# A change to a kernel

A Trainium2 kernel in Tile. Each change is traced through the code before it is run; then its result is given, and at the end why.

## The inputs

From the reference program:

~~~python
D_MODEL = 1024
BATCH = 1
SEQ = 512
DEPTH = 1
CHUNK = 64
CONV_CH = D_MODEL
CONV_WIDTH = 31
SG_WIDTH = D_MODEL
SG_HEADS = 8
SG_HEAD_DIM = SG_WIDTH // SG_HEADS
SG_BLOCK = 128
N_GROUPS = 4
EXPERTS_PER_GROUP = 8
N_EXPERTS = N_GROUPS * EXPERTS_PER_GROUP
TOP_K = 2
D_EXPERT = D_MODEL // 2
EXPERT_BLOCK = 256
IN_COLS = 2 * CONV_CH + 2 * SG_WIDTH + 2 * D_MODEL
EPS = 1e-6
DEPTH_2 = 2
N_META = 16
MIX_WIDTH = D_MODEL
ATTN_WIDTH = MIX_WIDTH // 2
CONV_WIDTH_2 = MIX_WIDTH - ATTN_WIDTH
HEAD_DIM = 64
N_Q_HEADS = ATTN_WIDTH // HEAD_DIM
N_KV_HEADS = 2
GROUP = N_Q_HEADS // N_KV_HEADS
KV_WIDTH = N_KV_HEADS * HEAD_DIM
CONV_GROUPS = 8
CONV_K = 3
WINDOW = 128
BLOCK = 128
LEAD_PAD = BLOCK - N_META
ROPE_THETA = 500000.0
ROT_DIM = HEAD_DIM // 4
D_FF = 4 * D_MODEL
IN_WIDTH = ATTN_WIDTH + 2 * KV_WIDTH + 3 * CONV_WIDTH_2
_drawn_inputs = setup_inputs
def setup_inputs(seed=0):
    out = dict(first_inputs(seed))
    for name, value in second_inputs(seed + 1).items():
        if name != "x":
            out[name + "_2"] = value
    return out
def setup_inputs(seed=0):
    import zlib
    import numpy as np
    out = dict(_drawn_inputs(seed))
    spreads = {}
    factors = {'sg_ln_g': 8.712,
     'b_sg': 18.482,
     'b_router_group': 50.854,
     'b_router_expert': 31.675,
     'sinks_2': 8.0,
     'conv_b': 3.312,
     'conv_ln_g': 5.864,
     'conv_ln_b': 6.898,
     'b_conv_out': 2.813,
     'sg_ln_b': 23.046,
     'b_sg_out': 3.339,
     'b_out': 3.79,
     'norm_ffn_g': 5.009}
    for name, (base, spread) in spreads.items():
        noise = np.random.default_rng([zlib.crc32(name.encode()), seed]).standard_normal(out[name].shape)
        drawn = base * np.exp(spread * noise) if base else spread * noise
        out[name] = __import__('jax').numpy.asarray(drawn.astype(out[name].dtype))
    for name, factor in factors.items():
        out[name] = (out[name] * factor).astype(out[name].dtype)
    return out
~~~

## The kernel

This version passes the check below. Parts that the changes do not touch are left out, as marked.

~~~python
from collections import deque
from contextlib import ExitStack
import numpy as np
import concourse.bacc as _bacc
import concourse.bass as bass
import concourse.tile as tile
from concourse import mybir
from concourse.bass import ds
from concourse.bass_utils import run_bass_kernel_spmd
F32 = mybir.dt.float32
F32R = mybir.dt.float32r
BF16 = mybir.dt.bfloat16
# ... lines 13 to 15 left out
AX = mybir.AxisListType
PSUM = bass.MemoryType.PSUM
D = 1024
KC = 8
T = 512
# ... lines 21 to 23 left out
UNIT = 1024
NE = 32
NSTAT = 2
NHEAVY = 6
KEY = 1024
NLIGHT = 8
EARLY = 3
# ... lines 31 to 39 stand in the diff
CKS = 39
PARTS = 5
COMB = 18
CWAIT = 3
GWAIT = 2
# ... lines 45 to 51 stand in the diff
        "end": (4, 8, 10, 15, 18, 21, 1, 4, 5),
    },
    {
        "conv": (7, 14, 15, 15, 24, 24, 1, 4, 5), "mlp": (4, 8, 11, 11, 18, 20, 1, 4, 5),
# ... lines 56 to 58 left out
SLOTS = (
    {
        "norm": 40, "rows": 49, "rest": 50, "keys": 54, "q0": 59, "q1": 59, "vrows": 61, "q2": 65, "q3": 70,
# ... lines 62 to 84 left out
        self.at, n = {}, 0
# ... lines 86 to 90 left out
    ("g_mix", 8), ("b_a1", 8), ("b_a2", 8), ("b_u", 8), ("b_ga", 8), ("b_gb", 8),
    ("conv_b", 8), ("cln_g", 8), ("cln_b", 8), ("b_co", 8), ("b_so", 8), ("b_out", 8),
    ("g_ffn", 8), ("g_fin", 8), ("g_sg", 8), ("conv_w", 8 * TAPS),
# ... lines 94 to 100 stand in the diff
    def __init__(self, nc, raw, parts, ahead):
        self.nc, self.raw, self.parts, self.ahead = nc, raw, parts, ahead
        self.todo, self.ready, self.split = deque(), deque(), 0
        self.late, self.loaded, self.lag = deque(), deque(), False
        self.n, self.spare = 0, {}
    def plan(self, *sources):
        self.todo.extend((s, True) for s in sources)
    def plan_raw(self, *sources):
        self.todo.extend((s, False) for s in sources)
# ... lines 110 to 116 left out
        hi = self.parts.tile([128, UNIT], F32R, tag="whi", name="whi")
        lo = self.parts.tile([128, UNIT], F32R, tag="wlo", name="wlo")
# ... lines 119 to 128 left out
    def begin(self, n, parts):
        src, m = [self.todo.popleft()[0] for _ in range(n)], UNIT // parts
        w = [self.raw.tile([128, UNIT], F32, tag="raw", name="raw") for _ in range(n)]
        for _ in range(n):
            self.ready.append((self.parts.tile([128, UNIT], F32R, tag="whi", name="whi"),
                               self.parts.tile([128, UNIT], F32R, tag="wlo", name="wlo")))
            self.split += 1
        pieces = [(i, slice(j * m, j * m + m)) for j in range(parts) for i in range(n)]
        self.cuts = deque((w[i], self.ready[i], s) for i, s in pieces)
        return [lambda i=i, s=s: self.nc.sync.dma_start(w[i][:, s], src[i][:, s]) for i, s in pieces]
    def cut(self, n):
        for _ in range(n):
            w, (hi, lo), s = self.cuts.popleft()
            self.nc.scalar.activation(hi[:, s], w[:, s], AF.Copy)
            self.nc.vector.tensor_tensor(lo[:, s], w[:, s], hi[:, s].bitcast(F32), op=ALU.subtract)
    def load(self, n):
        while self.todo and len(self.loaded) < n:
            src, cut = self.todo.popleft()
# ... lines 147 to 158 stand in the diff
        if u[1] is not None:
            self.split -= 1
        return u
    def prefetch(self, n):
        while (self.todo or self.loaded) and (not self.ready or self.split < n and len(self.ready) - self.split < 6):
            self._emit()
class Kernel:
    def __init__(self, tc, a, dbg=None):
        self.tc, self.nc, self.a, self.dbg = tc, tc.nc, a, dbg or {}
        self.bg = deque()
# ... lines 169 to 173 left out
        self.nc.vector.tensor_tensor(lo, src, hi.bitcast(F32), op=ALU.subtract)
    def mm3(self, out, whi, wlo, xhi, xlo, first, last):
        mm = self.nc.tensor.matmul
        mm(out, whi, xhi, start=first, stop=False)
        mm(out, whi, xlo, start=False, stop=False)
        mm(out, wlo, xhi, start=False, stop=last)
    def dense(self, ps, x, w=None, ks=range(KC)):
# ... lines 181 to 184 left out
    def mm3x(self, out, shi, slo, whi, wlo, first, last):
        mm = self.nc.tensor.matmul
        mm(out, shi, whi, start=first, stop=False)
        mm(out, shi, wlo, start=False, stop=False)
        mm(out, slo, whi, start=False, stop=last)
# ... lines 190 to 211 left out
        self.nc.tensor.matmul(ps, self.ones, diag, start=True, stop=True)
    def consts(self, pool):
# ... lines 214 to 216 left out
        self.ones = pool.tile([128, 128], F32, name="ones")
# ... lines 218 to 231 left out
    def cst(self, name, n=None):
        o, w = CS.at[name]
        return self.cs[:, o:o + (n or w)]
    def col(self, name, i):
        o, _ = C1.at[name]
        return self.c1[:, o + i:o + i + 1]
    TT = [(i * 128, 128) for i in range(NT)]
    def chunk(self, name, dt=F32):
        return self.ck.tile([128, T], dt, tag="ck", bufs=CKS, name=name)
    def bank(self, name, shape=(128, T)):
        return self.ps.tile(list(shape), F32, tag="bank", bufs=8, name=name)
    def block1(self, x1):
        nc, tc, a, ws = self.nc, self.tc, self.a, self.ws
        chunk, bank, col = self.chunk, self.bank, self.col
        tt, ts, stt, act = nc.vector.tensor_tensor, nc.vector.tensor_scalar, nc.vector.scalar_tensor_tensor, nc.scalar.activation
        mm = nc.tensor.matmul
        bg, lanes, due, state = deque(), deque(), [], {"credit": 0.0}
# ... lines 249 to 270 left out
        held = []
# ... lines 272 to 279 left out
        def later(steps, f):
            due.append([steps, f])
# ... lines 282 to 287 left out
        def products(ps, x, ahead=4):
# ... lines 289 to 295 left out
        with ExitStack() as es:
            rp = es.enter_context(tc.tile_pool(name="rp1", bufs=1, side="right", reuse_waits="tile"))
# ... lines 298 to 338 left out
                act(rp.tile([128, 1], F32, name="early"), self.eps, AF.Sigmoid)
# ... lines 340 to 465 left out
                            return bass.AP(tensor=a["rows"].tensor, offset=a["rows"].offset + i * D + h * T, ap=[[0, n], [1, T]])
# ... lines 467 to 513 left out
            def sg_bias():
                for h in range(2):
                    pw = bank("pw")
# ... lines 517 to 519 left out
            def sg_rows(i):
                pw = bank("pw")
# ... lines 522 to 545 left out
            def head(h):
# ... lines 547 to 589 left out
            def conv_out(c, p):
                stt(ga[c], p, col("b_co", c), ga[c], op0=ALU.add, op1=ALU.mult)
                tt(mixb[c], mixb[c], ga[c], op=ALU.add)
                mix.append((chunk("mh", F32R), chunk("ml", F32R)))
                self.split(*mix[c], mixb[c])
            p = [bank("p") for _ in range(3)]
# ... lines 596 to 600 left out
                conv_out(c, p[c])
        return mix
    def mixed(self, x1, mix, rp, rt):
# ... lines 604 to 609 stand in the diff
            nc.sync.dma_start(x[c], self.a["xT"][c])
        acc, hg = self.chunk("acc"), [None] * KC
        tok = rt.tile([128, NT, D], F32, name="tok")
        pl = [self.bank("pl") for _ in range(NT)]
        def tokens(c):
# ... lines 615 to 617 left out
            p = self.bank("pt")
# ... lines 619 to 621 left out
        early = [self.bank("p") for _ in range(2)]
# ... lines 623 to 643 left out
                nc.scalar.activation(rp.tile([128, 1], F32, name="warm"), self.eps, AF.Sqrt)
        tokens(KC - 1)
        return acc, tok, pl
    def warm(self, n, bank=None):
        p = (bank or self.bank)("warm")
        for _ in range(n):
            self.nc.tensor.matmul(p.rearrange("p (a b) -> p a b", a=4), self.ones_b,
                                  self.ones_b[:, None, :].to_broadcast([128, 4, 128]), start=True, stop=True)
    def router(self, acc, tok, pl, rp):
        nc, a = self.nc, self.a
        V, tt = nc.vector, nc.vector.tensor_tensor
        def new(name, *shape, dt=F32, pool=None):
            return (pool or rp).tile([128] + list(shape), dt, name=name)
        def keep(name, *shape, dt=F32):
            return new(name, *shape, dt=dt, pool=self.cp)
        def first(name, vals, m, iota, n):
            e = new(name + "_e", NT, n)
            tt(e, vals, m[:, :, None].to_broadcast([128, NT, n]), op=ALU.is_equal)
            io = iota[:, None, :].to_broadcast([128, NT, n])
            tt(e, e, io, op=ALU.mult)
            i = new(name + "_i", NT)
            V.tensor_reduce(i, e, op=ALU.min, axis=AX.X)
# ... lines 666 to 674 stand in the diff
        for t in range(NT):
            V.scalar_tensor_tensor(L[:, t], pl[t][:, :n], r[:, t:t + 1], br, op0=ALU.mult, op1=ALU.add)
        hh, hl = [[None] * 2 for _ in range(NT)], [[None] * 2 for _ in range(NT)]
        for h in range(2):
            for t in range(NT):
                hh[t][h] = self.chunk("hh", F32R)
                nc.scalar.activation(hh[t][h], tok[:, t, h * 512:h * 512 + 512], AF.Copy, scale=r[:, t:t + 1])
        self.hh, self.hl = hh, hl
        def lower(h):
            for t in range(NT):
                hl[t][h] = self.chunk("hl", F32R)
# ... lines 686 to 689 left out
        V.tensor_reduce(gm, gl, op=ALU.max, axis=AX.X)
# ... lines 691 to 695 left out
        e8 = new("e8", NT, 8)
        V.tensor_reduce(e8, m4.rearrange("p t g e -> p t e g"), op=ALU.add, axis=AX.X)
        v1, v2 = new("v1", NT), new("v2", NT)
        V.tensor_reduce(v1, e8, op=ALU.max, axis=AX.X)
        o1 = first("e1", e8, v1, self.cst("e8"), 8)
        V.scalar_tensor_tensor(e8, o1, -3.0e38, e8, op0=ALU.mult, op1=ALU.add)
        V.tensor_reduce(v2, e8, op=ALU.max, axis=AX.X)
        o2 = first("e2", e8, v2, self.cst("e8"), 8)
        A = []
# ... lines 705 to 708 left out
        A = [t.rearrange("p t g e -> p t (g e)") for t in A]
        As, Ab = new("As", NT, NE), new("Ab", NT, NE, dt=BF16)
        tt(Ab, A[0], A[1], op=ALU.add)
        tt(As, A[0], A[1], op=ALU.add)
# ... lines 713 to 722 left out
        cum, cnt = new("cum", NT, NE), new("cnt", NE)
        V.tensor_copy(cum, pk[:, :NT * NE].rearrange("p (t e) -> p t e", e=NE))
        self.rw = rw = keep("rw", NT, 64)
        V.scalar_tensor_tensor(rw[:, :, 0:NE], cum, 1.0, As, op0=ALU.add, op1=ALU.mult)
# ... lines 727 to 735 stand in the diff
            nc.scalar.activation(gd, gd, AF.Exp)
            nc.scalar.activation(ex, ex, AF.Exp)
            tt(gd[:, :, 0:1], gd[:, :, 0:1], gd[:, :, 1:2], op=ALU.add)
            tt(gd[:, :, 2:3], gd[:, :, 2:3], gd[:, :, 3:4], op=ALU.add)
            gs = new("gs", NT)
            tt(gs[:, :, None], gd[:, :, 0:1], gd[:, :, 2:3], op=ALU.add)
            V.scalar_tensor_tensor(w[0], ex, 1.0, gs, op0=ALU.add, op1=ALU.mult)
            V.reciprocal(w[0], w[0])
            tt(w[1], ex, w[0], op=ALU.mult)
            tt(tw, A[0], w[0][:, :, None].to_broadcast([128, NT, NE]), op=ALU.mult)
# ... lines 746 to 770 stand in the diff
                nc.tensor.transpose(pq[:64, t * 128:(t + 1) * 128], rw[:, t], self.ident)
            rwT = self.chunk("rwT")
            nc.scalar.activation(rwT[:64], pq[:64], AF.Copy)
            self.rwT = rwT
        def placed():
            pp = self.bank("pp")
            for t in range(NT):
                nc.tensor.matmul(pp[:, t * 64:(t + 1) * 64], self.rwT[:64, t * 128:(t + 1) * 128], perm[:64],
# ... lines 779 to 783 left out
        def keys():
# ... lines 785 to 787 left out
            V.scalar_tensor_tensor(junk, cnt, 1.0, self.cst("eye32"), op0=ALU.mult, op1=ALU.mult, accum_out=cc)
            tt(kc, cum, pk_[:, None, :].to_broadcast([128, NT, NE]), op=ALU.add)
            for i in range(2):
                tt(tw, A[i], kc, op=ALU.mult)
                k = keep(f"key{i}", NT)
                V.tensor_reduce(k, tw, op=ALU.add, axis=AX.X)
                self.key.append(k)
            for i in range(2):
                kd.append(self.chunk("kd"))
                self.diag(kd[i], self.key[i], self.TT)
        def keys_rows(i):
            pb, kb = self.bank("pb"), self.chunk("keyb")
# ... lines 800 to 807 stand in the diff
            over, self.nov, self.oov = new("over", NE), keep("nov", NE), keep("oov", NE)
            tt(over, pn[:, :NE], self.cst("cap"), op=ALU.subtract)
            V.tensor_scalar(self.nov, over, 0.0, None, op0=ALU.is_gt)
            for i in range(1, 4):
                V.scalar_tensor_tensor(self.nov, over, float(128 * i), self.nov, op0=ALU.is_gt, op1=ALU.add)
            self.ntot = keep("ntot", 1, dt=I32)
            with nc.allow_low_precision(reason="a small count"):
                V.tensor_reduce(self.ntot, self.nov, op=ALU.add, axis=AX.X)
        def starts(i):
            g = self.chunk("gt").rearrange("p (a b) -> p a b", b=NE)
            tt(g, self.cst("iota32")[:, None, :].to_broadcast([128, 16, NE]),
               self.cst("iota32")[:, i * 16:i * 16 + 16, None].to_broadcast([128, 16, NE]), op=ALU.is_lt)
            tt(g, g, self.nov[:, None, :].to_broadcast([128, 16, NE]), op=ALU.mult)
            V.tensor_reduce(self.oov[:, i * 16:i * 16 + 16], g, op=ALU.add, axis=AX.X)
# ... lines 822 to 853 stand in the diff
                        out.append(due.pop(0))
                due = [("down", g, b, k) for k in range(4)]
        return out + due
    def expert_units(self):
        we, nc = self.a["we"], self.nc
        state = {}
        def src(p, j):
            def get():
                if p < NSTAT:
                    return we[p, j]
                if p not in state:
                    state[p] = nc.sync.value_load(self.eoi[0:1, p:p + 1], min_val=0, max_val=NE - 1)
# ... lines 866 to 880 stand in the diff
        P = []
# ... lines 882 to 894 stand in the diff
    def gather(self, g, *cs):
        blocks, P = self.groups[g], self.onehot[g]
        n = 128 * len(blocks)
        pg = [self.bank("pg") for _ in cs]
        for s, src in enumerate((self.hh, self.hl)):
            for p, c in zip(pg, cs):
                for t in range(NT):
                    self.nc.tensor.matmul(p[:, :n], src[t][c // 4][:, (c % 4) * 128:(c % 4) * 128 + 128],
                                          P[t], start=s == t == 0, stop=s == 1 and t == NT - 1)
        for p, c in zip(pg, cs):
            self.nc.scalar.activation(self.gathered(g, c), p[:, :n], AF.Copy)
    def gathered(self, g, c):
        n = 128 * len(self.groups[g])
        k = T // n
        return self.xg[g][c // k][:, c % k * n:c % k * n + n]
    def experts(self, x1, rp, rest):
        nc, ws = self.nc, self.ws
# ... lines 912 to 928 stand in the diff
        acc = {}
# ... lines 930 to 945 stand in the diff
            V.tensor_copy(us, acc["gu"][1])
            return gs, us
        def hidden(g, b, gs, us):
            pt = [self.bank("gT"), self.bank("uT")]
            for src, dst in zip((gs, us), pt):
                for f in range(4):
                    s = slice(f * 128, f * 128 + 128)
                    nc.tensor.transpose(dst[:, s], src[:, s], self.ident)
            h = hs[g, b] = self.chunk("hs")
            nc.scalar.activation(h, pt[0], AF.Silu)
            V.tensor_tensor(h, h, pt[1], op=ALU.mult)
# ... lines 957 to 985 stand in the diff
            else:
                both = [rp.tile([128, UNIT], F32R, tag="y", bufs=6, name="y") for _ in range(2)]
            for h in range(2):
                yh, yl = (t[:, h * T:h * T + T] for t in both)
                nc.scalar.activation(yh, py[h], AF.Copy, scale=wc)
                V.scalar_tensor_tensor(yl, py[h], wc, yh.bitcast(F32), op0=ALU.mult, op1=ALU.subtract)
                ys.append((yh, yl))
            return ys, pt
        def combine(batch, c, bank=self.bank):
            pc = bank("pc")
            last = len(batch) - 1
# ... lines 997 to 1002 left out
        class Spread:
            def __init__(self):
                self.pieces, self.left, self.credit = deque(), 1, 0.0
            def put(self, pieces, slots, wait):
                self.pieces.extend(pieces)
                self.left, self.credit, self.wait = slots, 0.0, wait
            def slot(self, n=1):
                if self.pieces:
                    self.left -= n
                    self.wait -= n
                    if self.wait < 0:
                        self.credit += n * len(self.pieces) / max(self.left + n, 1)
                        self.run(int(self.credit + 1e-6))
            def run(self, n):
                for _ in range(min(n, len(self.pieces))):
                    self.credit -= 1
                    self.pieces.popleft()()
        gathers, combines = Spread(), Spread()
        def slot(n=1):
            gathers.slot(n)
            combines.slot(n)
        def later(batch):
# ... lines 1025 to 1057 stand in the diff
                    ahead = steps.index(("gu", g + 1, 0, 0)) - i
                    gathers.put([lambda g=g, c=c: self.gather(g + 1, c) for c in range(KC)]
                                + [lambda g=g: setup_weights(g + 1)], ahead - 1, GWAIT if g else 0)
# ... lines 1061 to 1071 stand in the diff
        tt, ts, stt = V.tensor_tensor, V.tensor_scalar, V.scalar_tensor_tensor
        ctr = rp.tile([128, 1], F32, name="ctr")
        V.memset(ctr, 0.0)
        n = nc.values_load(self.ntot[0:1, 0:1], min_val=0, max_val=NE + 16)
        with tc.For_i(0, n, 1):
            def new(name, *shape, dt=F32):
                return rp.tile([128] + list(shape), dt, name=name)
            d, m, kk = new("od", NE), new("om", NE), new("ok", NE)
            ts(d, self.oov, ctr, -1.0, op0=ALU.subtract, op1=ALU.mult)
            tt(m, self.nov, d, op=ALU.is_gt)
            stt(m, d, 0.0, m, op0=ALU.is_ge, op1=ALU.mult)
            stt(kk, self.cst("iota32"), float(KEY), self.cst("cap"), op0=ALU.mult, op1=ALU.add)
            stt(kk, d, 128.0, kk, op0=ALU.mult, op1=ALU.add)
            key, ef, ei = new("okey", 1), new("oef", 1), new("oei", 1, dt=I32)
            stt(kk, kk, 1.0, m, op0=ALU.mult, op1=ALU.mult, accum_out=key)
            stt(m, m, 1.0, self.eo, op0=ALU.mult, op1=ALU.mult, accum_out=ef)
            V.tensor_copy(ei, ef)
            ts(ctr, ctr, 1.0, None, op0=ALU.add)
            e = nc.sync.value_load(ei[0:1, 0:1], min_val=0, max_val=NE - 1)
            io = self.chunk("oio")[:, :128]
            ts(io, self.cst("iota128"), key, None, op0=ALU.add)
            P, Pw, Pt = self.chunk("oP"), self.chunk("oPw"), self.chunk("oPt")
            for t in range(NT):
                s = slice(t * 128, t * 128 + 128)
                k0, k1 = (self.key[i][:, t:t + 1] for i in range(2))
                w0, w1 = (self.wts[i][:, t:t + 1] for i in range(2))
                ts(P[:, s], io, k0, None, op0=ALU.is_equal)
                stt(P[:, s], io, k1, P[:, s], op0=ALU.is_equal, op1=ALU.add)
                ts(Pw[:, s], io, k0, w0, op0=ALU.is_equal, op1=ALU.mult)
                ts(Pt[:, s], io, k1, w1, op0=ALU.is_equal, op1=ALU.mult)
            tt(Pw, Pw, Pt, op=ALU.add)
            pw = self.bank("pw")
            for t in range(NT):
                mm(pw[:, 0:1], Pw[:, t * 128:t * 128 + 128], self.ones[:, 0:1], start=t == 0, stop=t == NT - 1)
            wc = new("owc", 1)
            V.tensor_copy(wc, pw[:, 0:1])
            xs = []
            for q in range(2):
                p = self.bank("pg")
                for j in range(4):
                    o = p[:, j * 128:j * 128 + 128]
                    for t in range(NT):
                        for i, src in enumerate((self.hh, self.hl)):
                            mm(o, src[t][q][:, j * 128:j * 128 + 128].bitcast(F32), P[:, t * 128:t * 128 + 128],
                               start=t + i == 0, stop=t + i == NT)
                xs.append(self.chunk("ox"))
                V.tensor_copy(xs[q], p)
            pgu = [self.bank("gate"), self.bank("up")]
            def weights(j, h):
                w = self.chunk("ow")
                nc.sync.dma_start(w, self.a["we"][ds(e, 1), j].rearrange("o p n -> (o p) n")[:, h * 512:h * 512 + 512])
                return w
            for j in range(8):
                for h in range(2):
                    c = 2 * (j // 2) + h
                    mm(pgu[j % 2], xs[c // 4][:, (c % 4) * 128:(c % 4) * 128 + 128], weights(j, h),
                       start=c == 0, stop=c == KC - 1)
            gus, pT = [], []
            for i in range(2):
                gus.append(self.chunk("ogu"))
                V.tensor_copy(gus[i], pgu[i])
                pT.append(self.bank("oT"))
                for f in range(4):
                    mm(pT[i][:, f * 128:f * 128 + 128], gus[i][:, f * 128:f * 128 + 128], self.ident, start=True, stop=True)
            hid = self.chunk("oh")
            nc.scalar.activation(hid, pT[0], AF.Silu)
            tt(hid, hid, pT[1], op=ALU.mult)
            py = [self.bank("y0"), self.bank("y1")]
            for k in range(4):
                for h in range(2):
                    mm(py[h], hid[:, k * 128:k * 128 + 128], weights(8 + k, h), start=k == 0, stop=k == 3)
            base = new("obase", 1)
            ts(base, self.cst("pid"), key, None, op0=ALU.add)
            PT = self.chunk("oPT")
            ts(PT, self.keyb[0], base, None, op0=ALU.is_equal)
            stt(PT, self.keyb[1], base, PT, op0=ALU.is_equal, op1=ALU.add)
            ys = [self.chunk("oy") for _ in range(2)]
            for h in range(2):
                ts(ys[h], py[h], wc, None, op0=ALU.mult)
            for c in range(KC):
                pc = self.bank("pc")
                mm(pc, ys[c // 4][:, (c % 4) * 128:(c % 4) * 128 + 128], PT, start=True, stop=True)
                tt(x1[c], x1[c], pc, op=ALU.add)
    NM = 16
    N2 = 528
    MID = 272
# ... lines 1158 to 1160 left out
    def pair(self, name):
        return self.p2.tile([128, 2, 512], F32, tag="mm", bufs=3, name=name)
# ... lines 1163 to 1175 left out
    def products(self, units, outs, x, hook=None, order=range(KC)):
        mm = self.nc.tensor.matmul
# ... lines 1178 to 1185 left out
    def parts(self, ps, meta):
# ... lines 1187 to 1190 left out
    def dense2(self, x, meta=True, hook=None):
        u, ps = self.ws.get(), self.pair("p")
        self.products([u], [self.parts(ps, meta)], x, hook)
        return self.whole(ps, meta)
    class Maker:
        def __init__(self, order, *stages):
            self.order, self.stages, self.n = list(order), stages, 0
        def step(self):
# ... lines 1199 to 1206 left out
    def leave(self, x, meta, evac, chain, make, at):
        us, ps = [self.ws.get(2) for _ in range(3)], [self.pair("p") for _ in range(3)]
# ... lines 1209 to 1227 left out
    def enter(self, x, meta, chain, makers, evac, at, order=range(KC)):
        us, ps = [self.ws.get(2 - i) for i in range(3)], [self.pair("p") for _ in range(3)]
# ... lines 1230 to 1248 left out
    class Chain:
        def __init__(self, k, mean, meta, cols=None):
            self.k, self.mean, self.meta, self.cols = k, mean, meta, cols
            self.acc = [k.c2.tile([128, k.MID], F32, tag="acc", bufs=4, name="acc") for _ in range(2)]
# ... lines 1253 to 1308 left out
                t = k.c2.tile([128, 4], F32, tag="pw", bufs=4, name="pw")
# ... lines 1310 to 1320 left out
                t = [k.c2.tile([128, 4], F32, tag="pw", bufs=4, name="pw") for _ in range(2)]
# ... lines 1322 to 1330 left out
        o, _ = C2.at[name]
# ... lines 1332 to 1339 left out
    def block2(self, h, left, out):
        nc, a = self.nc, self.a
        V = nc.vector
        tt, ts, stt = V.tensor_tensor, V.tensor_scalar, V.scalar_tensor_tensor
# ... lines 1344 to 1361 left out
        of, op = C1.at["g_fin"][0], C2.at["pre"][0]
# ... lines 1363 to 1397 left out
        us, ps = [self.ws.get(2 - i) for i in range(3)], [self.pair("p") for _ in range(3)]
        self.products(us, [self.parts(p, True) for p in ps], aa, first)
        early = []
# ... lines 1401 to 1439 left out
        for l in range(2):
# ... lines 1441 to 1559 left out
            def tile(t):
                u = Tile()
                u.nq, u.q0 = 128, NM + t * 128
                u.k0 = 0 if t == 0 else u.q0 - 128
                u.ncol = 144 if t == 0 else 256
                u.m0 = 256 - u.ncol
                own = vtok[:, t * 128:t * 128 + 128]
                if t == 0:
                    u.blocks = [(0, NM, vmeta), (NM, 128, own)]
                else:
                    u.blocks = [(0, 128, vtok[:, t * 128 - 128:t * 128]), (128, 128, own)]
                return u
# ... lines 1572 to 1692 left out
            sq, hid, ff = Chain(mean, meta), [], []
            early = []
# ... lines 1695 to 1698 left out
            pw = None
            for qt in range(4):
# ... lines 1701 to 1707 left out
                else:
                    hid = []
# ... lines 1710 to 1717 left out
                for c in range(KC if qt < 3 else 5):
# ... lines 1719 to 1727 left out
                    if qt == 2 and c == 0:
                        pw = sq.powers()
# ... lines 1730 to 1737 left out
            if last:
                def put(make):
                    def out_(hf):
                        order, normed, plus = make(hf)
# ... lines 1742 to 1752 left out
            else:
                aa, early = [None] * KC, []
# ... lines 1755 to 1775 left out
def rope_consts():
    d = np.arange(128) % 64
    pos = np.arange(528, dtype=np.float32)
    inv = np.power(np.float32(500000.0), -np.arange(0, 16, 2, dtype=np.float32) / np.float32(16)).astype(np.float32)
    ang = (pos[None, :] * inv[d % 8][:, None]).astype(np.float32).astype(np.float64)
    on = (d < 16)[:, None]
# ... lines 1782 to 1789 left out
    ok = np.where(j < 128, j > q, j - 128 <= q)
    return tab, rot, np.where(ok, 0.0, -1.0e30).astype(np.float32)
def shape_consts():
    p, rows = np.arange(128), lambda v: np.broadcast_to(np.asarray(v), (128, len(v)))
    e = np.arange(NE)
    v = {
        "ident": p[:, None] == p, "tri": p[:, None] < p, "ii": p[:, None] % 64 == np.arange(64),
        "eye32": p[:, None] % 32 == e,
        "iota64": rows(np.arange(64)), "iota128": rows(p), "iota32": rows(e),
        "g4": rows(np.arange(4) - 4), "e8": rows(np.arange(8) - 8),
# ... lines 1800 to 1806 stand in the diff
    f = lambda n: np.asarray(i[n], dtype=np.float32)
    w_in, b_in = f("w_in")[0], f("b_in")[0]
    blocks = [w_in[:, j * D:(j + 1) * D] for j in range(6)]
    bb = [b_in[j * D:(j + 1) * D] for j in range(6)]
    cols = lambda v: v.reshape(-1, 128).T
    o = {}
    o["xT"] = np.ascontiguousarray(f("x")[0].T.reshape(KC, 128, T))
# ... lines 1814 to 1853 left out
        c2.append(np.concatenate([v[n] for n in C2.at], axis=1))
# ... lines 1855 to 1865 left out
def body(tc, a):
    nc = tc.nc
    with ExitStack() as es:
# ... lines 1869 to 1871 left out
        parts = es.enter_context(tc.tile_pool(name="parts", bufs=PARTS))
        es.enter_context(tc.manual_schedule())
        k.consts(cp)
        k.ws = Stream(nc, raw, parts, 3)
        k.ws.plan(*[a["w1"][i] for i in range(a["w1"].shape[0])])
        k.expert_units()
        k.ws.plan(*[a["w2"][i] for i in range(a["w2"].shape[0])])
# ... lines 1879 to 1883 left out
        with ExitStack() as e1:
            k.ck = e1.enter_context(tc.tile_pool(name="ck", bufs=1))
            k.ps = e1.enter_context(tc.tile_pool(name="ps", bufs=1, space=PSUM))
            mix = k.block1(x2)
# ... lines 1888 to 1893 stand in the diff
                    left = k.experts(x2, rp, rest)
        k.c2 = es.enter_context(tc.tile_pool(name="c2", bufs=1, reuse_waits="tile"))
        k.p2 = es.enter_context(tc.tile_pool(name="p2", bufs=1, space=PSUM, reuse_waits="tile"))
        k.block2(h, left, a["out"])
def kernel(**inputs):
    arrays = pack(inputs)
    nc = _bacc.Bacc("TRN2", target_bir_lowering=False, num_devices=1)
    a = {n: nc.dram_tensor(f"in_{n}", v.shape, F32, kind="ExternalInput").ap() for n, v in arrays.items()}
    a["out"] = nc.dram_tensor("out_0", [KC, 128, T], F32, kind="ExternalOutput").ap()
# ... lines 1903 to 1906 left out
~~~

## The check

Each version is built for the chip and then run in the instruction-level simulator with its race detector on. The run must end, and the outputs must be finite and agree with the reference within bounds. A version can fail by a data race, a semaphore race, a deadlock, NaN or inf, wrong values, a read of memory that it has not written, or a refusal by the build. The simulator fills memory that was never written with NaN and refuses most reads of bytes that still belong to an earlier tile. Tile gives a tile its slot at its first write; tiles of one tag take their slots in the order in which the code first writes them, while other ready work may be reordered; a deadlock over slots is found when the kernel is built.

## Change 1, to the kernel above

~~~diff
--- before.py
+++ after.py
@@ -31,9 +31,12 @@
 STEP = 0.66
 LATE = 2
 LOAD = 5
+NCH = 6
 EXTRA = 6
 RING = 18
 TAIL = 8
+AHEAD = 0
+OVER = 3
 RST = 10
 POS = (1, 3, 4)
 RAW = 8
@@ -45,7 +48,7 @@
 FIRST = 4
 NFIN = 2
 SQL = 3
-ORDER = ("QH", "LH", "QH", "LH", "QH", "LH", "QL")
+ORDER = ("MH",) * 6 + ("MM",)
 TURNS = (
     {
         "conv": (4, 12, 15, 16, 24, 24, 2, 4, 8), "mlp": (6, 10, 12, 15, 14, 24, 1, 4, 6),
@@ -94,7 +97,7 @@
 ])
 CS = Cols([
     ("ident", 128), ("tri", 128), ("ii", 64), ("eye32", 32), ("iota64", 64), ("iota128", 128), ("iota32", 32),
-    ("g4", 4), ("e8", 8), ("sort", 32), ("cap", 32), ("off", 1), ("pid", 1), ("p64", 1), ("p32", 1),
+    ("g4", 4), ("e8", 8), ("sort", 32), ("cap", 32), ("off", 1), ("pid", 1), ("p64", 1), ("p3", 1),
 ])
 C2 = Cols([("pre", 8), ("post", 8), ("mpre", 8), ("mpost", 8), ("ag", 4), ("cg", 4), ("cw", 12)])
 class Stream:
@@ -147,12 +150,18 @@
             new = self.spare.get(self.n)
             w = new() if new else self.raw.tile([128, UNIT], F32, tag="raw", name="raw")
             self.n += 1
-            self.nc.sync.dma_start(w, src() if callable(src) else src)
+            s = src() if callable(src) else src
+            if isinstance(w, list):
+                for i, t in enumerate(w):
+                    self.nc.sync.dma_start(t, s[:, i * T:i * T + T])
+            else:
+                self.nc.sync.dma_start(w, s)
             self.loaded.append((w, cut))
     def take(self):
         if not self.ready:
             self._emit()
-        return self.ready.popleft()[0]
+        w = self.ready.popleft()[0]
+        return w if isinstance(w, list) else [w[:, :T], w[:, T:]]
     def get(self, ahead=None):
         self.prefetch(1 + (self.ahead if ahead is None else ahead))
         u = self.ready.popleft()
@@ -604,6 +613,8 @@
         nc = self.nc
         wr = rp.tile([128, KC, 4 + NE], F32, name="wr")
         nc.sync.dma_start(wr, self.a["wr"])
+        self.br, br = rp.tile([128, 4 + NE], F32, name="br"), self.a["br"]
+        nc.sync.dma_start(self.br, bass.AP(tensor=br.tensor, offset=br.offset, ap=[[0, 128], [1, 4 + NE]]))
         x = []
         for c in range(KC):
             x.append(self.chunk("x0"))
@@ -666,9 +677,7 @@
             o = new(name + "_o", NT, n)
             tt(o, io, i[:, :, None].to_broadcast([128, NT, n]), op=ALU.is_equal)
             return o
-        n = 4 + NE
-        br = new("br", n)
-        nc.sync.dma_start(br, bass.AP(tensor=a["br"].tensor, offset=a["br"].offset, ap=[[0, 128], [1, n]]))
+        n, br = 4 + NE, self.br
         pr, r = self.bank("pr"), new("r", NT)
         self.rstd_cols(pr, r, self.TT, acc, self.mean[:, :1])
         L = new("L", NT, n)
@@ -727,9 +736,8 @@
         V.tensor_scalar(rw[:, :, 0:NE], rw[:, :, 0:NE], -1.0, None, op0=ALU.add)
         V.tensor_copy(cnt, pn[:, :NE])
         tw, junk = new("tw", NT, NE), new("junk", NE)
-        pos, perm = new("pos", NE), new("perm", 64)
+        pos, perm, pc = new("pos", NE), new("perm", 64), new("pc", 1)
         w = self.wts = [keep("w1", NT), keep("w2", NT)]
-        gt = [self.chunk("gt") for _ in range(2)]
         def weights():
             ex = new("ex", NT)
             tt(ex, v2, v1, op=ALU.subtract)
@@ -746,25 +754,25 @@
             tt(rw[:, :, NE:], A[1], w[1][:, :, None].to_broadcast([128, NT, NE]), op=ALU.mult)
             tt(rw[:, :, NE:], rw[:, :, NE:], tw, op=ALU.add)
         def order():
-            ck = new("ck", NE)
+            ck, own = new("ck", NE), new("own", 1)
             V.scalar_tensor_tensor(ck, cnt, float(NE), self.cst("sort"), op0=ALU.mult, op1=ALU.add)
-            for i in range(2):
-                g = gt[i].rearrange("p (a b) -> p a b", b=NE)
-                tt(g, ck[:, None, :].to_broadcast([128, 16, NE]),
-                   ck[:, i * 16:i * 16 + 16, None].to_broadcast([128, 16, NE]), op=ALU.is_gt)
-                V.tensor_reduce(pos[:, i * 16:i * 16 + 16], g, op=ALU.add, axis=AX.X)
-            pc = new("pc", 1)
-            V.scalar_tensor_tensor(junk, pos, 1.0, self.cst("eye32"), op0=ALU.mult, op1=ALU.mult, accum_out=pc)
-            V.tensor_scalar(pc, pc, self.cst("off"), None, op0=ALU.add)
-            V.tensor_scalar(perm, self.cst("iota64"), pc, None, op0=ALU.is_equal)
+            V.scalar_tensor_tensor(junk, ck, 1.0, self.cst("eye32"), op0=ALU.mult, op1=ALU.mult, accum_out=own)
+            V.scalar_tensor_tensor(junk, ck, own, self.ones[:, :NE], op0=ALU.is_gt, op1=ALU.mult, accum_out=pc)
+            po = new("po_", 1)
+            V.tensor_scalar(po, pc, self.cst("off"), None, op0=ALU.add)
+            V.tensor_scalar(perm, self.cst("iota64"), po, None, op0=ALU.is_equal)
         def order_pe():
-            weights()
             po = self.bank("po")
             nc.tensor.matmul(po[:, :NE], self.cst("pid")[:NE].to_broadcast([NE, 128]), perm[:NE, :NE],
                              start=True, stop=True)
+            nc.tensor.matmul(po[:, NE:2 * NE], pc[:NE].to_broadcast([NE, 128]), self.cst("eye32")[:NE],
+                             start=True, stop=True)
+            return po
+        def order_end(po):
             self.eo, self.eoi = keep("eo", NE), keep("eoi", NE, dt=I32)
             V.tensor_copy(self.eoi, po[:, :NE])
             V.tensor_copy(self.eo, po[:, :NE])
+            V.tensor_copy(pos, po[:, NE:2 * NE])
         def rows():
             pq = self.bank("pq")
             for t in range(NT):
@@ -800,8 +808,6 @@
             nc.tensor.matmul(pb, self.ones, kd[i], start=True, stop=True)
             nc.scalar.activation(kb, pb, AF.Copy)
             self.keyb.append(kb)
-        def pause():
-            pass
         def overs():
             pn = self.bank("pn")
             nc.tensor.matmul(pn[:, :NE], cc[:NE].to_broadcast([NE, 128]), perm[:NE, :NE], start=True, stop=True)
@@ -822,32 +828,35 @@
         def begin():
             self.xg, self.onehot = {}, {}
             self.setup(0)
-            self.warm(8)
+            self.warm(12)
+            order()
             lower(0)
+            self.gather(0, 0, 1, 2, 3)
+            po = order_pe()
             lower(1)
-            self.gather(0, 0, 1, 2, 3)
-            order()
+            order_end(po)
             self.gather(0, 4, 5)
             self.gather(0, 6, 7)
-        return begin, [order_pe, rows, placed, keys, pause, pause, lambda: keys_rows(0), lambda: keys_rows(1), overs, lambda: starts(0), lambda: starts(1)]
+        return begin, ([weights, rows, placed, keys], [lambda: keys_rows(0), lambda: keys_rows(1)],
+                       [overs, lambda: starts(0), lambda: starts(1)])
     @staticmethod
     def places():
         o = NSTAT + NHEAVY
         left = {
-            "H": [[p] for p in range(NSTAT, o)],
-            "L": [[p, p + 1] for p in range(o, o + NLIGHT, 2)],
-            "Q": [list(range(p, p + 4)) for p in range(o + NLIGHT, NE, 4)],
+            "H": [[(p, 0, 128)] for p in range(NSTAT, o)],
+            "M": [[(p, 0, 64), (p + NLIGHT, 64, 32), (p + 2 * NLIGHT, 96, 32)] for p in range(o, o + NLIGHT)],
         }
-        groups = [[list(range(NSTAT))]]
+        groups = [[[(p, 64 * p, 64) for p in range(NSTAT)]]]
         for pair in ORDER:
             groups.append([left[x].pop(0) for x in pair])
         assert not any(left.values())
         return groups
     @staticmethod
     def steps(groups):
-        out, due = [], []
+        out = [("gu", 0, 0, i) for i in range(8)] + [("down", 0, 0, k) for k in range(4)]
+        due = []
         for g, blocks in enumerate(groups):
-            for b in range(len(blocks)):
+            for b in range(len(blocks) if g else 0):
                 for i in range(8):
                     out.append(("gu", g, b, i))
                     while due and i >= FIRST + (7 - FIRST) * (4 - len(due)) // 4:
@@ -866,15 +875,22 @@
                 return we[ds(state[p], 1), j].rearrange("o p n -> (o p) n")
             return get
         groups = self.groups = self.places()
-        for kind, g, b, j in self.steps(groups):
-            self.ws.plan_raw(*[src(p, j + 8 * (kind == "down")) for p in groups[g][b]])
-        first = self.a["w1"].shape[0] - 2
+        steps = [[src(p, j + 8 * (kind == "down")) for p, _, _ in groups[g][b]] for kind, g, b, j in self.steps(groups)]
+        head, steps = sum(steps[:12], []), steps[12:]
+        self.ws.plan_raw(*head[16:], *head[NCH:16], *head[:NCH])
+        for units in steps:
+            self.ws.plan_raw(*units)
+        first, n = self.a["w1"].shape[0] - 2, len(head)
         for e in range(12 * NE - TAIL):
-            i = e if e < RING else (e - EXTRA) % RING
-            if e in range(RING, RING + EXTRA) or i < RAW:
-                continue
-            tag = ("whi", "wlo")[(i - RAW) % 2]
-            self.ws.spare[first + e] = lambda tag=tag: self.ws.parts.tile([128, UNIT], F32, tag=tag, name="ew")
+            i = (e - n - EXTRA) % RING if e >= n + EXTRA else (e + RING - RAW) % RING if e < RING else None
+            if i is not None and i < RING - RAW:
+                tag = ("whi", "wlo")[i % 2]
+                self.ws.spare[first + e] = lambda tag=tag: self.ws.parts.tile([128, UNIT], F32, tag=tag, name="ew")
+        for e in range(RING, n):
+            self.ws.spare[first + e] = lambda: [self.chunk("cw") for _ in range(2)]
+    def preload(self):
+        u = [self.ws.take() for _ in range(12 * NSTAT)]
+        self.head = deque(u[-NCH:] + u[8:-NCH] + u[:8])
     def setup(self, g):
         blocks, table = self.groups[g], self.rwp if g else self.rw
         nb = len(blocks)
@@ -882,13 +898,16 @@
         for i in range(2):
             pt = self.chunk("P", F32R)[:, :2 * nb * 128].rearrange("p (t n) -> p t n", t=2)
             for b, ps in enumerate(blocks):
-                n = len(ps)
-                m = 128 // n
-                io = self.cst("iota128", m)
-                self.nc.vector.tensor_tensor(
-                    pt[:, :, b * 128:b * 128 + 128].rearrange("p t (q j) -> p t q j", q=n),
-                    io[:, None, None, :].to_broadcast([128, 2, n, m]),
-                    table[:, 2 * i:2 * i + 2, ps[0]:ps[0] + n, None].to_broadcast([128, 2, n, m]), op=ALU.is_equal)
+                for m in sorted({m for _, _, m in ps}):
+                    own = [(p, o) for p, o, n in ps if n == m]
+                    n, p, o = len(own), own[0][0], b * 128 + own[0][1]
+                    step = own[1][0] - p if n > 1 else 1
+                    io = self.cst("iota128", m)
+                    self.nc.vector.tensor_tensor(
+                        pt[:, :, o:o + n * m].rearrange("p t (q j) -> p t q j", q=n),
+                        io[:, None, None, :].to_broadcast([128, 2, n, m]),
+                        table[:, 2 * i:2 * i + 2, p:p + (n - 1) * step + 1:step, None].to_broadcast([128, 2, n, m]),
+                        op=ALU.is_equal)
             P += [pt[:, 0], pt[:, 1]]
         self.xg[g] = [self.chunk("xg") for _ in range(2 * nb)]
         self.onehot[g] = P
@@ -912,17 +931,16 @@
         V, mm = nc.vector, nc.tensor.matmul
         groups, xg, onehot = self.groups, self.xg, self.onehot
         wsl, hs = {}, {}
-        first = self.a["w1"].shape[0] - 2 + RING
+        first = self.a["w1"].shape[0] - 2 + 12 * NSTAT
         for i in range(EXTRA):
             ws.spare[first + i] = lambda: rp.tile([128, UNIT], F32, tag="y", bufs=6, name="spare")
         def setup_weights(g):
             table = self.rwp if g else self.rw
             pw = self.bank("pw")
             for b, ps in enumerate(groups[g]):
-                m = 128 // len(ps)
-                for q, p in enumerate(ps):
+                for p, o, m in ps:
                     for t in range(NT):
-                        mm(pw[q * m:q * m + m, b:b + 1], onehot[g][t][:, b * 128 + q * m:b * 128 + q * m + m].bitcast(F32),
+                        mm(pw[o:o + m, b:b + 1], onehot[g][t][:, b * 128 + o:b * 128 + o + m].bitcast(F32),
                            table[:, t, NE + p:NE + p + 1], start=t == 0, stop=t == NT - 1)
             wsl[g] = rp.tile([128, 2], F32, tag="wsl", bufs=4, name="wsl")
             V.tensor_copy(wsl[g][:, :len(groups[g])], pw[:, :len(groups[g])])
@@ -930,16 +948,14 @@
         def gu(g, b, j):
             if j == 0:
                 acc["gu"] = self.bank("gate"), self.bank("up")
-            n = len(groups[g][b])
-            m = 128 // n
-            w = [ws.take() for _ in range(n)]
+            ps = groups[g][b]
+            w = [ws.take() if g else self.head.popleft() for _ in ps]
             po = acc["gu"][j % 2]
             for kk in range(2):
                 c = 2 * (j // 2) + kk
                 x = self.gathered(g, c)[:, b * 128:b * 128 + 128]
-                for q in range(n):
-                    mm(po[q * m:q * m + m], x[:, q * m:q * m + m], w[q][:, kk * 512:kk * 512 + 512],
-                       start=c == 0, stop=c == KC - 1)
+                for (_, o, m), u in zip(ps, w):
+                    mm(po[o:o + m], x[:, o:o + m], u[kk], start=c == 0, stop=c == KC - 1)
         def gu_end():
             gs, us = self.chunk("gs"), self.chunk("us")
             nc.scalar.activation(gs, acc["gu"][0], AF.Copy)
@@ -957,29 +973,27 @@
         def to_tokens(g, b, final):
             ps = groups[g][b]
             base = rp.tile([128, 1], F32, tag="base", bufs=2, name="base")
-            V.tensor_scalar(base, self.cst({1: "pid", 2: "p64", 4: "p32"}[len(ps)]), float(ps[0] * KEY), None, op0=ALU.add)
+            V.tensor_scalar(base, self.cst({1: "pid", 2: "p64", 3: "p3"}[len(ps)]), float(ps[0][0] * KEY), None, op0=ALU.add)
             pt = ws.parts.tile([128, UNIT], F32R, tag="whi", name="PT")[:, :T] if final else self.chunk("PT", F32R)
             V.tensor_scalar(pt, self.keyb[0], base, None, op0=ALU.is_equal)
             V.scalar_tensor_tensor(pt, self.keyb[1], base, pt.bitcast(F32), op0=ALU.is_equal, op1=ALU.add)
             return pt
         def down(g, b, k, final):
-            n = len(groups[g][b])
-            m = 128 // n
+            ps = groups[g][b]
             if k == 0:
-                acc["y"] = to_tokens(g, b, final), [self.bank("y0"), self.bank("y1")]
-            pt, py = acc["y"]
-            w = [ws.take() for _ in range(n)]
+                acc["y"] = [self.bank("y0"), self.bank("y1")]
+            py = acc["y"]
+            w = [ws.take() if g else self.head.popleft() for _ in ps]
             if final and k == 0:
                 ws.load(LOAD)
             if final and k == 3:
                 ws.prefetch(LATE)
             for h in range(2):
-                for q in range(n):
+                for q, ((_, o, m), u) in enumerate(zip(ps, w)):
                     i = (h + q) % 2
-                    mm(py[i][q * m:q * m + m], hs[g, b][:, k * 128 + q * m:k * 128 + q * m + m], w[q][:, i * 512:i * 512 + 512],
-                       start=k == 0, stop=k == 3)
+                    mm(py[i][o:o + m], hs[g, b][:, k * 128 + o:k * 128 + o + m], u[i], start=k == 0, stop=k == 3)
         def down_end(g, b, final):
-            pt, py = acc["y"]
+            pt, py = to_tokens(g, b, final), acc["y"]
             ys, wc = [], wsl[g][:, b:b + 1]
             if final:
                 both = [ws.parts.tile([128, UNIT], F32R, tag=n, name="y") for n in ("whi", "wlo")]
@@ -1025,33 +1039,40 @@
             if batch:
                 combines.run(99)
                 combines.put([lambda c=c: combine(batch, c) for c in range(KC)], COMB, CWAIT)
+        early, keyrows, rest = rest
+        early = dict(zip((1, 3, 4, 5, 7), early + [lambda: setup_weights(0)]))
         rest = deque(rest)
         batch, prev = [], None
-        rest.insert(8, lambda: setup_weights(0))
         steps = self.steps(groups)
         for i, (kind, g, b, j) in enumerate(steps):
             if kind == "down":
                 final = i >= len(steps) - 4
                 if final and j == 0:
-                    later(batch)
-                    batch = []
                     combines.run(len(combines.pieces) - 5)
                     hidden(*prev)
-                    combines.run(len(combines.pieces) - 3)
+                if not g and j == 0:
+                    gathers.run(2)
+                    hidden(*prev)
+                    gathers.run(2)
+                    prev = None
                 down(g, b, j, final)
-                slot()
+                if final:
+                    combines.run(2)
+                else:
+                    slot()
+                if not g and j < 2:
+                    keyrows[j]()
                 if j == 3:
                     batch.append(down_end(g, b, final))
                     if final:
                         combines.run(99)
                         self.warm(WARM1)
-                        self.overflow(x1, rp)
                         return [lambda bank, c=c: combine(batch, c, bank) for c in range(KC)]
                     if len(batch) == 2:
                         later(batch)
                         batch = []
                 continue
-            if b == 0 and j == (0 if g else POS[2] + 1):
+            if b == 0 and j == (0 if g else 5):
                 gathers.run(99)
                 if g + 1 < len(groups):
                     self.setup(g + 1)
@@ -1061,11 +1082,17 @@
             gu(g, b, j)
             if j == 1 and prev:
                 hidden(*prev)
-            if rest and (j > 1 if g else j in POS or j > POS[2]):
+            if not g and j in early:
+                early[j]()
+            if g and rest and j > 1:
                 rest.popleft()()
             slot()
             if j == 7:
                 prev = (g, b) + gu_end()
+                if (g, b) == (OVER, len(groups[g]) - 1):
+                    gathers.run(99)
+                    ws.load(AHEAD)
+                    self.overflow(x1, rp)
     def overflow(self, x1, rp):
         nc, tc = self.nc, self.tc
         V, mm = nc.vector, nc.tensor.matmul
@@ -1800,7 +1827,7 @@
         "sort": rows(NE - 1 - e + np.where(e < NSTAT, (NSTAT - e) * 2 ** 17, 0)),
         "cap": rows(np.select([e < NSTAT, e < NSTAT + NHEAVY, e < NSTAT + NHEAVY + NLIGHT], [64, 128, 64], 32)),
         "off": np.where((p >= 32) & (p < 64), 32, 0)[:, None], "pid": p[:, None], "p64": p[:, None] % 64 + KEY * (p[:, None] // 64),
-        "p32": p[:, None] % 32 + KEY * (p[:, None] // 32),
+        "p3": np.where(p < 64, p, p % 32 + KEY * np.where(p < 96, 8, 16))[:, None],
     }
     return np.concatenate([v[n] for n in CS.at], axis=1).astype(np.float32)
 def pack(i):
@@ -1888,6 +1915,7 @@
             with tc.tile_pool(name="rs", bufs=1, side="right", reuse_waits="tile") as rs:
                 with tc.tile_pool(name="rt", bufs=1, side="right", reuse_waits="tile") as rt:
                     acc, tok, pl = k.mixed(x2, mix, rs, rt)
+                    k.preload()
                     begin, rest = k.router(acc, tok, pl, rs)
                     begin()
                 with tc.tile_pool(name="rp", bufs=1, side="right", reuse_waits="tile") as rp:
~~~

### Trace

1. The hunks in order.
 - Constants: NCH=6, AHEAD=0, OVER=3; ORDER becomes six "MH" and one "MM".
 - CS: column `p32` becomes `p3`, same width.
 - Stream: `load` accepts a list of two half tiles; `take` returns two halves.
 - `mixed`: `br` is loaded there, into the pool that `router` also uses.
 - `order`: ranks by partition, with `pos` recovered by a second matmul in bank `po`.
 - `begin`/`rest`: new order of the router pieces.
 - `places`, `steps`, `expert_units`, `preload`: new blocks, group 0 first, 24 head units, 12 of them `cw` chunks.
 - `setup`, `setup_weights`, `gu`, `down`, `to_tokens`: variable slices (p, o, m).
 - `experts`: new schedule; `overflow` moves to the end of group 3.
 - Host constant `p3`; `k.preload()` before the router.

2. Placement. H holds ranks 2..7. M holds (p,0,64), (p+8,64,32), (p+16,96,32) for p=8..15, so ranks 8..31 once each. ORDER uses 6 H and 6+2 M, so the assert holds. `cap` is 64 for ranks 0-1, 128 for 2-7, 64 for 8-15, 32 for 16-31, which equals the m values. `p3` gives p below 64, p%32+8192 for 64..95 and p%32+16384 from 96; with base p*KEY these are keys of ranks p, p+8, p+16. Closed.

3. `setup` with an M block, b=1, p=8: m=32 gives own=[(16,64),(24,96)], n=2, o=192, step=8, table slice 16:25:8, two elements. The m=64 case has n=1 and slice 8:9:1. All 128 columns are written. Group 0: n=2, step 1, columns 0..127. Closed.

4. Do the partial-column matmuls disturb each other? `po[o:o+m]` starts at 0, 64 and 96, covering quadrants {0,1}, {2}, {3}. The Trainium skill's PSUM page says a starting matmul clears bits only in the quadrants it writes, so the three groups in one bank stay separate. In `down`, i=(h+q)%2 gives each q both banks, and `u[i]` matches the bank half. In `order_pe` the two products are complete single matmuls on disjoint columns; clearing bits leaves the first data intact.

5. Ranking. `own` is ck at e=p%32; values stay under about 280,000, exact in fp32. `pc` counts ck greater than own, the former `pos` of that expert. `po[:, NE:2*NE]` is the sum of pc[k]*eye32[k,e], thus pc[e] on all partitions. `pc` is no longer overwritten, because the offset goes into `po_`. `pos` is written in `order_end`, before `keys` at j=5. `perm` is written in `order`, before `order_pe`.

6. `begin`: `gather(0,0..3)` reads only half 0 of hh and hl, made by the router and `lower(0)`. `lower(1)` precedes the gathers of 4..7. Banks: four pg, one po, then two pg; below eight. `tok` is last read by `lower(1)`, inside the `rt` scope.

7. Head order. Loads e=0..7 carry head[16:24] in raw, e=8..17 carry head[6:16] in whi/wlo (i=0..9, five of each), e=18..23 carry head[0:6] as chunk pairs. `preload` builds u[18:24]+u[8:18]+u[:8], which is head[0..23]. `gu` pops 16, `down` pops 8. Data matches ranks 0 and 1, which `sort` pins.

8. Does `preload` load e=24 before its spare exists? `_emit` is left out. `ws.load(LOAD)` at the end and `ws.load(AHEAD)` with 0 fit a take that loads only what it pops; nothing printed shows more. Then e=24 is loaded in group 1, after `experts` sets its spares and after `eoi` exists.

9. Slots of tag "y", 6. `down_end(0,0)` takes two before the six spares e=24..29. With 24..27 in four slots, can 28 be stuck? Group 1 j=0 consumes 24..26 and its matmuls are already issued, so a slot frees without needing 28. The two ys of group 0 stay until the first pair's combines, but slots come from what is free. Later: 4 for a pair plus 2, with eight combines spread over 18 slots, and the next claim 24 slots on. Closed.

10. Chunks, 39. Start of group 0: cw 12, hh/hl 16, P 2, xg 2 = 32, plus short ones. cw is gone after j=2. At j=5 and after: 16 + P 2 + xg 2 + next P 2 + xg 4 + kd 2 + keyb 2 + rwT + gs/us + hs, about 34. The cw DMAs wait on chunks of mix, x0 whose readers are emitted earlier. No cycle found.

11. Group 0 schedule. weights j=1, rows 3, placed 4; setup(1) at j=5 reads `rwp` from placed; keys 5; setup_weights(0) at 7 after weights. At down j=0 the gu result goes through `hidden`, prev becomes None; keyrows at j=0,1 write `keyb` before `down_end` calls `to_tokens`. In group 1, j>1 pops overs and both starts, long before group 3's overflow reads `nov`, `oov`, `ntot`.

12. Overflow in the middle. At (3,1) j=7 the downs of b0 (at i=4,4,5,6) are done and gather 4 is flushed, so P of group 4 is free. Live: 16 + keyb 2 + xg 4 + gs/us 2 + PT of a pair, about 26; the loop needs some ten more. hh, hl, key, wts and eo live on. x1 is only added to, so pending combines may follow. Registers in `state` for the last block are sync values not rewritten.

13. End. 15 blocks: seven pairs, then the final one alone, so `batch` is empty there and dropping the flush loses nothing. Combines: run to 5 left, then 2 at each of four downs; all eight done. whi: two prefetched splits, PT, y = 4 of 5. e=372..375 sit in parts and are read at k=0,1; e=376..383 fill the 8 raw slots, and w2 loads reuse 376, 377, read at k=1.

14. Weighing. No fault was followed to a failure. The riskiest new accesses are the y spares claimed behind group 0's ys, closed by the consumption of e=24..26 at j=0, and the loop in mid-stream, closed by the slot counts. The hidden `_emit` leaves some doubt, a slot deadlock being the likeliest failure. The forecast is a pass.

Verdict before the run: it passes the check (chance of passing: 75 in 100).

### Result

The version deadlocked.

~~~text
DeadlockException: Deadlock detected!
Tile oio_5291 (needed by I-5255, BassTileLoopBlock from kernel.py::1103) is waiting for a slot of tag 'ck' of pool 'ck' (bufs=39); only 26 of that tag's slots are held (by PT_5016, PT_5222, gs_5235, hh_3442, hh_3444, hh_3446, hh_3448, hh_3450, hh_3452, hh_3454, hh_3456, hl_3589, hl_3591, hl_3593, hl_3595, hl_3640, hl_3642, hl_3644, hl_3646, keyb_3907, keyb_3915, us_5236, xg_4796, xg_4797, xg_4798, xg_4799), but this control-flow block can't start until as many are free as its body uses.
If the tiles on a line above must be live at the same time, raise bufs= for their tag or give some of them another tag.
  line 1931, in kernel: with tile.TileContext(nc) as tc:
~~~

## Trying a fix

The loop of `overflow` cannot start: 26 of the 39 `ck` slots are held, leaving 13, and the body uses more. The 26 are sixteen `hh`/`hl`, two `keyb`, four `xg` of group 4, `gs`, `us` and two `PT`. All are read after the loop or in it, so none frees first. Step 12 has the 26, but its ten for the body is wrong: the body makes 36 chunks, 24 of them `ow`. The change's call at `(OVER, len(groups[g]) - 1)` set this off; at the end far fewer chunks were live. A repair must bound the body at 13 or below. Reusing tiles inside the body does that and keeps the loop in mid-stream; widening `CKS` would need space that is not shown.

~~~diff
--- before.py
+++ after.py
@@ -1142,9 +1142,10 @@
                             mm(o, src[t][q][:, j * 128:j * 128 + 128].bitcast(F32), P[:, t * 128:t * 128 + 128],
                                start=t + i == 0, stop=t + i == NT)
-                xs.append(self.chunk("ox"))
+                xs.append((Pw, Pt)[q])
                 V.tensor_copy(xs[q], p)
             pgu = [self.bank("gate"), self.bank("up")]
+            ow = [self.chunk("ow") for _ in range(4)]
             def weights(j, h):
-                w = self.chunk("ow")
+                w = ow[(2 * j + h) % 4]
                 nc.sync.dma_start(w, self.a["we"][ds(e, 1), j].rearrange("o p n -> (o p) n")[:, h * 512:h * 512 + 512])
                 return w
@@ -1170,8 +1171,8 @@
             base = new("obase", 1)
             ts(base, self.cst("pid"), key, None, op0=ALU.add)
-            PT = self.chunk("oPT")
+            PT = P
             ts(PT, self.keyb[0], base, None, op0=ALU.is_equal)
             stt(PT, self.keyb[1], base, PT, op0=ALU.is_equal, op1=ALU.add)
-            ys = [self.chunk("oy") for _ in range(2)]
+            ys = xs
             for h in range(2):
                 ts(ys[h], py[h], wc, None, op0=ALU.mult)
~~~

The body now makes eleven chunks: `oio`, three one-hots, four `ow`, two `ogu` and `oh`. Eleven fit in 13 even if none is freed inside the body. Each reused tile is rewritten only after its last reader in code order, and Tile orders those accesses. The new risk is the PSUM tag: the body makes 17 banks over eight slots, but no bank appears live at the call. A fault in left-out code could still show. A pass is likely. Chance of passing: 80 in 100.

The patched version passed the check.

The run confirms that the loop can start in mid-stream once its body makes eleven chunks; the patched version was not run on a chip. The patch cures the fault and keeps the change. It bounds overlap: at most four `ow` loads can be in flight. The reuse of `Pw`/`Pt`, `P` and `xs` is not proven necessary, since no run tested a hunk alone. "A repair must bound the body at 13 or below" is too strict: issuing `hidden(*prev)` and the pending combines before the call would also leave more slots, though no run shows whether enough. Whether `n` was above zero in the check is not printed, so the values through the reused tiles rest on the code order.

## Why change 1 failed

The rule comes from the message: the block "can't start until as many are free as its body uses". How the builder derives that need is not printed; 36 calls are only an upper limit. Before the change the overflow ran after the last `down_end`. The `hh`, `hl` and `keyb` chunks that the loop reads left at most 21 slots, and the same body passed, so its need lies from 14 to 21. There the readers of all `gs`, `us`, `xg` and `PT` chunks stand before the loop.

On a chip. The build stops while the instructions are being ordered, so no program exists and nothing reaches a chip.

The trace in hindsight. Step 12 went wrong at "the loop needs some ten more". That number was never counted, and 26 + 10 = 36 looked safe under 39.

Its 26 outside chunks were right. `hidden(*prev)`, the pending combines and group 4's products stand behind `self.overflow(x1, rp)`, so eight of them could not be released before the loop, and the loop itself reads the other eighteen.

Step 14 named the loop among the two riskiest points and a slot deadlock as the likeliest failure, but it called the loop "closed by the slot counts" and laid its remaining doubt on the hidden `_emit`.

Two slips do not touch the result. Step 1 says that 12 of the 24 head units are `cw` chunks; six units are, each a pair, which makes twelve chunks. The block of step 3, p=8 with b=1, does not occur: p=8 is block 0 of its group, so its `o` is 64, and the table slice is the same.

To carry over. When a control-flow block such as `For_i` is added or moved, list the tiles of each tag whose last accesses are issued in it or behind it, and compare the slots left with what the whole body needs. The number of `tile()` calls of that tag in it, helper functions included, together with any tiles made before it and first written in it, is only an upper limit: this body made 36 for `ck` and passed at the old site with at most 21 slots free. If the slots left fall below that limit, the move is not shown to be safe. Reusing tiles inside the body lowers the limit.
